# A change to a kernel

A Trainium2 kernel in Tile. Each change is traced through the code before it is run; then its result is given, and at the end why.

## The inputs

From the reference program:

~~~python
D_MODEL = 1024
BATCH = 1
SEQ = 256
DEPTH = 1
HEAD_DIM = 64
A_HEADS = 6
IDX_HEADS = 8
IDX_DIM = 64
A_TOPK_MAX = 256
A_Q_BLOCK = 128
B_SLOTS = 4
B_PATTERNS = ((128, 1), (512, 4), (2048, 16))
B_GROUPS = 3
B_PAD = 2048
B_Q_BLOCK = 64
C_HEADS = 6
C_BLOCK = 256
C_TOPK = 3
C_Q_CHUNK = 32
N_BUCKETS = 32
MAX_DISTANCE = 2048
N_BIAS_HEADS = A_HEADS + B_GROUPS * B_SLOTS + C_HEADS
D_FF = 4 * D_MODEL
PLE_DIM = 256
N_BRANCH = 3
ALPHA = (2 * DEPTH) ** 0.25
BETA = (8 * DEPTH) ** -0.25
LN_EPS = 1e-5
NEG = -1e30
IN_WIDTHS = (
    A_HEADS * HEAD_DIM, HEAD_DIM, HEAD_DIM,
    IDX_HEADS * IDX_DIM, IDX_DIM, IDX_HEADS,
    B_GROUPS * B_SLOTS * HEAD_DIM, B_SLOTS * HEAD_DIM, B_SLOTS * HEAD_DIM,
    C_HEADS * HEAD_DIM, C_HEADS * HEAD_DIM, C_HEADS * HEAD_DIM,
)
D_IN = sum(IN_WIDTHS)
SPLIT_POINTS = tuple(int(c) for c in np.cumsum(IN_WIDTHS)[:-1])
kernel_name = "hybrid_dsa_dilated_moba_deepnorm"
_drawn_inputs = setup_inputs
def setup_inputs(seed: int = 0) -> dict:
    key = jax.random.key(seed)
    ks = jax.random.split(key, 20)
    def nrm(k, shape, fan_in, gain=1.0):
        return jax.random.normal(k, shape, jnp.float32) * (gain * fan_in ** -0.5)
    def small(k, shape, s=0.02):
        return jax.random.normal(k, shape, jnp.float32) * s
    a_w = A_HEADS * HEAD_DIM
    b_w = B_SLOTS * HEAD_DIM
    c_w = C_HEADS * HEAD_DIM
    return {
        "x": jax.random.normal(ks[0], (BATCH, SEQ, D_MODEL), jnp.float32),
        "p": jax.random.normal(ks[1], (DEPTH, BATCH, SEQ, PLE_DIM), jnp.float32),
        "w_in": nrm(ks[2], (DEPTH, D_MODEL, D_IN), D_MODEL),
        "w_gate": nrm(ks[3], (DEPTH, D_MODEL, N_BRANCH * D_MODEL), D_MODEL),
        "w_br_a": nrm(ks[4], (DEPTH, a_w, D_MODEL), a_w, BETA),
        "w_br_b": nrm(ks[5], (DEPTH, b_w, D_MODEL), b_w, BETA),
        "w_br_c": nrm(ks[6], (DEPTH, c_w, D_MODEL), c_w, BETA),
        "w_out": nrm(ks[7], (DEPTH, D_MODEL, D_MODEL), D_MODEL, BETA),
        "ln1_g": 1.0 + small(ks[8], (DEPTH, D_MODEL)),
        "ln1_b": small(ks[9], (DEPTH, D_MODEL)),
        "w_up": nrm(ks[10], (DEPTH, D_MODEL, D_FF), D_MODEL, BETA),
        "w_down": nrm(ks[11], (DEPTH, D_FF, D_MODEL), D_FF, BETA),
        "w_ple_gate": nrm(ks[12], (DEPTH, D_MODEL, D_MODEL), D_MODEL),
        "w_ple": nrm(ks[13], (DEPTH, PLE_DIM, D_MODEL), PLE_DIM, BETA),
        "ln2_g": 1.0 + small(ks[14], (DEPTH, D_MODEL)),
        "ln2_b": small(ks[15], (DEPTH, D_MODEL)),
        "rel_bias": small(ks[16], (N_BUCKETS, N_BIAS_HEADS), 0.1),
    }
def setup_inputs(seed=0):
    import zlib
    import numpy as np
    out = dict(_drawn_inputs(seed))
    spreads = {}
    factors = {'ln1_g': 23.368,
     'ln1_b': 22.182,
     'ln2_g': 23.767,
     'ln2_b': 23.732,
     'rel_bias': 8.0,
     'p': 3.133,
     'w_ple_gate': 4.668,
     'w_ple': 3.118}
    for name, (base, spread) in spreads.items():
        noise = np.random.default_rng([zlib.crc32(name.encode()), seed]).standard_normal(out[name].shape)
        drawn = base * np.exp(spread * noise) if base else spread * noise
        out[name] = __import__('jax').numpy.asarray(drawn.astype(out[name].dtype))
    for name, factor in factors.items():
        out[name] = (out[name] * factor).astype(out[name].dtype)
    return out
~~~

## The kernel

This version passes the check below.

~~~python
import math
from contextlib import ExitStack
import numpy as np
import concourse.bass as bass
import concourse.tile as tile
from concourse import mybir
from concourse._compat import with_exitstack
F32 = mybir.dt.float32
F32R = mybir.dt.float32r
ALU = mybir.AluOpType
AF = mybir.ActivationFunctionType
AX = mybir.AxisListType
PSUM = bass.MemoryType.PSUM
DRAM = bass.MemoryType.DRAM
D = 1024
S = 256
KT = D // 128
DH = 64
N_BUCKETS = 32
MAX_DISTANCE = 2048
N_BIAS = 24
TOPK = 64
ALPHA = 2.0 ** 0.25
EPS = 1e-5
NEG = -1e30
GONE = -3e38
N_U = 384
AQ, AK, AV, IQ, IK, IW, BQ, BK, BV, CQ, CK, CV = (
    0, 384, 448, 512, 1024, 1088, 1096, 1864, 2120, 2376, 2760, 3144)
AHEAD = 4
FIRST = 4
DV = 640
EARLY = 6
TASKS = ("4 va 5 g 6 7 g 8 g g 9 g 10 11 g 12 g g vb g 13 14 g g 15 16 g g 17 18 g g "
         "19 g c 20 g c g c 21 g c g c g c g g g c c a a a a o o o o").split()
class Apart:
    def __init__(self, t, at):
        self.t, self.at = t, at
    def __getitem__(self, key):
        o = self.at[key[1].start // 128]
        return self.t[:, o:o + 128]
    def runs(self, a, b):
        i, end = a // 128, b // 128
        while i < end:
            j = i + 1
            while j < end and self.at[j] - self.at[j - 1] == self.at[i + 1] - self.at[i]:
                j += 1
            yield 128 * i, 128 * j
            i = j
    def view(self, a, b):
        i, n = a // 128, (b - a) // 128
        step = self.at[i + 1] - self.at[i] if n > 1 else 128
        t = self.t[:, self.at[i]:self.at[i] + n * step]
        return t.rearrange("p (k c) -> p k c", c=step)[:, :, 0:128]
def blocks(t, a, b):
    return (t.view(a, b) if isinstance(t, Apart) else
            t[:, a:b].rearrange("p (k c) -> p k c", c=128))
class Weights:
    def __init__(self, tc, raw, part):
        self.tc, self.nc = tc, tc.nc
        self.raw, self.part = raw, part
        self.units, self.done, self.parts, self.after = [], 0, {}, ()
        self.subs, self.copies, self.loads = [], [], []
    def add(self, src, n, hi=None, lo=None, stage=None, by="v", urgent=0, at=(0, 0)):
        i = len(self.units)
        self.units.append((src, n, hi, lo, stage, by, urgent, at))
        return i
    def _split(self, u):
        nc = self.nc
        src, n, hi, lo, r, by, _, at = self.units[u]
        if callable(src):
            r = src()
        elif r is None:
            r = self.raw.tile([128, 1024], F32, name="raw", tag="raw")[:, :n]
        if not callable(src):
            self.loads.append(nc.sync.dma_start(r, src).ins)
        if hi is None:
            hi = self.part.tile([128, 1088], F32R, name="whi", tag="whi")
            lo = self.part.tile([128, 1216], F32R, name="wlo", tag="wlo")
            hi, lo = (t[:, o:o + n] if isinstance(o, int) else Apart(t, o)
                      for t, o in zip((hi, lo), at))
        for a, b in hi.runs(0, n) if isinstance(hi, Apart) else ():
            i = nc.scalar.copy(blocks(hi, a, b), blocks(r, a, b))
        if not isinstance(hi, Apart):
            i = nc.scalar.copy(hi, r)
        self.copies.append(i.ins)
        if by == "d":
            nc.scalar.mul(lo, r, -1.0)
            self.subs.append(nc.gpsimd.dma_start(lo, r, accum_op=ALU.add).ins)
            self.parts[u] = (hi, lo)
            return
        c = n if by == "v" else by * n // 1024
        for e, c0, c1 in ((nc.vector, 0, c), (nc.gpsimd, c, n)):
            if not isinstance(lo, Apart):
                if c0 < c1:
                    x = slice(c0, c1)
                    i = e.tensor_tensor(lo[:, x], r[:, x], hi[:, x].bitcast(F32),
                                        op=ALU.subtract)
                continue
            for x in lo.runs(c0, c1):
                i = e.tensor_tensor(blocks(lo, *x), blocks(r, *x), blocks(hi, *x).bitcast(F32),
                                    op=ALU.subtract)
        self.subs.append(i.ins)
        self.parts[u] = (hi, lo)
    def get(self, i, ahead=AHEAD):
        while self.done <= min(i + ahead, len(self.units) - 1):
            with ExitStack() as held:
                held.enter_context(self.tc.high_priority(offset=self.units[self.done][6]))
                ins = self.after
                if self.units[self.done][2] is not None:
                    ins = (*ins, self.copies[-1], self.subs[-1])
                for x in ins:
                    held.enter_context(self.tc.issue_after(x))
                self._split(self.done)
            self.done += 1
        return self.parts.pop(i)
@with_exitstack
def hybrid_layer(ctx: ExitStack, tc: tile.TileContext, x0, xn, pT, wqk, wva, wvb, wg, wbc, wba,
                 wout, wup, wdn, wpg, wple, lnrow, rel, gone, out):
    nc = tc.nc
    pe, act, dve, pool = nc.tensor, nc.scalar, nc.vector, nc.gpsimd
    keep = ctx.enter_context(tc.tile_pool(name="keep", bufs=1))
    raw = ctx.enter_context(tc.tile_pool(name="raw", bufs=5))
    part = ctx.enter_context(tc.tile_pool(name="part", bufs=5))
    queries = ctx.enter_context(ExitStack())
    qpool = queries.enter_context(tc.tile_pool(name="q", bufs=8))
    dram = ctx.enter_context(tc.tile_pool(name="dr", bufs=1, space=DRAM))
    mm = ctx.enter_context(tc.tile_pool(name="mm", bufs=3, space=PSUM))
    banks = ctx.enter_context(tc.tile_pool(name="banks", bufs=1, space=PSUM))
    W = Weights(tc, raw, part)
    def turns(ids):
        while True:
            for i in ids:
                yield banks.tile([128, 512], F32, name=f"b{i}", tag=f"b{i}")
    ps_s, ps_t, ps_v, ps_a = turns((0, 1, 2)), turns((3,)), turns((4,)), turns((0, 1, 3, 2, 4))
    ident = keep.tile([128, 128], F32, name="ident")
    pool.memset(ident, 0.0)
    eye = pool.affine_select(ident, ident, pattern=[[-1, 128]], compare_op=ALU.not_equal, fill=1.0,
                             base=0, channel_multiplier=1)
    half = keep.tile([128, 1], F32, name="half")
    warm = keep.tile([128, 1], F32, name="warm")
    ph = keep.tile([128, 2, S], F32R, name="ph")
    pl = keep.tile([128, 2, S], F32R, name="pl")
    pool.memset(half, -0.5)
    with tc.high_priority(offset=1000):
        act.activation(warm, half, AF.Exp)
    t = banks.tile([128, 512], F32, name="b4", tag="b4")
    for _ in range(13):
        pe.transpose(t[:, 0:128], ident, ident)
    pin = tc.keep_in_program_order
    def prod(ps, a, b, first, last, hold=False, more=False, low=2):
        terms = [(0, 0), (0, 1)]
        terms.insert(low, (1, 0))
        for n, (x, y) in enumerate(terms):
            i = pe.matmul(ps, lhsT=a[x], rhs=b[y], start=first and n == 0, stop=last and n == 2,
                          skip_group_check=more)
            if hold and n == 0:
                pin(i)
        return i
    def wide(t, cs):
        h, o = cs.start // 512 * 512, cs.start % 512 // 2
        t = t[:, h:h + 512].rearrange("p (a c) -> p c a", a=2)
        return t[:, o:o + (cs.stop - cs.start) // 2]
    def pairs(ps):
        return ps.rearrange("p (c a) -> p c a", a=2)
    def inturn(t):
        return t.rearrange("p (a c) -> p c a", a=2)
    def order(ps):
        return ps.rearrange("p (c a) -> p a c", a=2)
    def halves(t):
        return t.rearrange("p (a c) -> p a c", a=2)
    def gemm(ps, units, xs, k=0, ahead=AHEAD):
        for u in units:
            hi, lo = W.get(u, ahead)
            for o in range(0, hi.shape[1], 128):
                prod(pairs(ps), (hi[:, o:o + 128], lo[:, o:o + 128]), xs[k], k == 0, k == len(xs) - 1,
                     low=TURN["g"][k])
                k += 1
    mid = ctx.enter_context(ExitStack())
    pm = mid.enter_context(tc.tile_pool(name="pm", bufs=1))
    one = ctx.enter_context(ExitStack())
    right = lambda n, b: one.enter_context(tc.tile_pool(name=n, bufs=b, side="right"))
    p1, k1, kp = (right(n, b) for n, b in (("p1", 1), ("k1", 2), ("kp", 3)))
    xh = p1.tile([128, KT, S], F32R, name="xh")
    xl = p1.tile([128, KT, S], F32R, name="xl")
    xs = [(inturn(xh[:, k]), inturn(xl[:, k])) for k in range(KT)]
    n_u = [0]
    G = pm.tile([128, 24, S], F32, name="G")
    early = G.rearrange("p i s -> p (i s)").rearrange("p (u c) -> p u c", c=1024)
    def add(*a, at=(0, 0), by=DV):
        i = n_u[0]
        n_u[0] += 1
        stage = early[:, i - 5] if 5 <= i < 5 + EARLY else None
        return W.add(*a, by=by if i < 58 or by == "d" else "v", at=at, stage=stage)
    LOW = {"g": (8, 168, 328, 488, 648, 776, 904, 1032), "c": (40, 200, 360, 520, 648),
           "a": (40, 200, 360, 520, 680, 840)}
    TURN = {"g": (0, 2, 1, 2, 2, 0, 1, 2), "c": (2, 0, 2, 1, 2), "a": (2, 1, 2, 2, 2, 0)}
    u_q = [[] for _ in range(FIRST)]
    u_g, u_bc, u_ba, u_out = [], [], [], []
    for t in TASKS:
        if t == "va":
            u_va = [add(wva[i], 656) for i in range(4)]
        elif t == "vb":
            u_vb = [add(wvb[i], 768, at=(56, 56)) for i in range(4)]
        elif t in "gcao":
            u, w, n = {"g": (u_g, wg, 1024), "c": (u_bc, wbc, 640), "a": (u_ba, wba, 768),
                       "o": (u_out, wout, 1024)}[t]
            u.append([add(w[len(u)], n, at=(40, LOW[t]) if t in LOW else (0, 0),
                          by=615 if t == "c" else DV)])
        else:
            u_q.append([add(wqk[int(t) - FIRST], 1024, at=(40, LOW["g"]))])
    def toeplitz(h0, step):
        t = tp.tile([128, 3, 256], F32, name="T", tag="T")
        for i in range(3):
            nc.sync.dma_start(t[:, i], bass.AP(
                tensor=tabd.tensor, offset=tabd.offset + (h0 + i * step) * N_U + 1,
                ap=[[1, 128], [1, 256]]))
        return t
    def natural(t, i, a, b):
        return t[:, i, 256 - b:256 - a][:, ::-1]
    pts = [p1.tile([128, 3, 2, 128], F32R, name=f"pt{i}") for i in range(2)]
    idx = p1.tile([128, 384], F32, name="idx")
    am = p1.tile([128, 384], F32, name="am")
    V = p1.tile([128, 2, 11, 128], F32R, name="V")
    iw = p1.tile([128, 2, 8], F32, name="iw")
    relt = pm.tile([128, 56], F32, name="gap")[0:N_BIAS, 0:N_BUCKETS]
    tab = am[0:N_BIAS]
    with tc.issue_after(eye.ins):
        pool.dma_start(relt, rel)
    far = idx[0:N_BIAS, 128:384]
    b = _buckets()
    ends = np.nonzero(np.diff(b, append=-1))[0] + 1
    with tc.issue_after(pool.tensor_copy(far[:, 0:16], relt[:, 0:16]).ins):
        pool.dma_start(tab, gone)
    for k, (n0, n1) in enumerate(zip(ends[15:-1], ends[16:])):
        pool.tensor_copy(far[:, n0:n1], relt[:, 16 + k:17 + k].to_broadcast([N_BIAS, n1 - n0]))
    pool.tensor_tensor(tab[:, 128:384], tab[:, 128:384], far, op=ALU.subtract)
    tabd = dram.tile([N_BIAS, N_U], F32, name="tabd")
    pool.dma_start(tabd, tab)
    pool.memset(idx, 0.0)
    pool.affine_select(idx[:, 0:128], idx[:, 0:128], pattern=[[-1, 128]], compare_op=ALU.is_ge,
                       fill=NEG, base=0, channel_multiplier=1)
    pool.affine_select(idx[:, 128:384], idx[:, 128:384], pattern=[[-1, 256]],
                       compare_op=ALU.is_ge, fill=NEG, base=128, channel_multiplier=1)
    QC = (slice(0, 128), slice(128, 384))
    def mmbank(shape):
        t = mm.tile([128, 512], F32, name="mm", tag="mm")
        return t[:, 0:256] if shape == 256 else t
    last = [None, None]
    banks_first = [False]
    def freed(*ins):
        if banks_first[0]:
            W.after = tuple(i.ins for i in ins)
        return ins[0].ins
    def q_pair(ps, scale=-0.125):
        q = qpool.tile([128, 2, S], F32R, name="q", tag="q")
        hi, lo, ps = halves(q[:, 0]), halves(q[:, 1]), order(ps)
        i = (act.mul(hi, ps, scale),
             dve.scalar_tensor_tensor(lo, ps, scale, hi.bitcast(F32), op0=ALU.mult,
                                      op1=ALU.subtract))
        freed(*i)
        last[:] = (x.ins for x in i)
        return q
    def k_pair(a, b=None):
        k = (kp if b is None else k1).tile([128, 2, S], F32R, name="k", tag="k")
        for d, ps in ((slice(0, 128), a),) if b is None else ((slice(0, 64), a),
                                                             (slice(64, 128), b)):
            hi, lo, ps = halves(k[d, 0]), halves(k[d, 1]), order(ps)
            freed(act.copy(hi, ps), dve.tensor_tensor(lo, ps, hi.bitcast(F32), op=ALU.subtract))
        return k
    n_g, n_c = [0], [0]
    def fill(what):
        for w in what:
            if w == "g":
                ps = mmbank(256)
                gemm(ps, u_g[n_g[0]], xs)
                freed(act.activation(halves(G[:, n_g[0]]), order(ps), AF.Tanh, scale=0.5))
                n_g[0] += 1
                continue
            f = n_c[0]
            n_c[0] += 1
            hi, lo = W.get(u_bc[f][0])
            ps = mmbank(512).rearrange("p (i s) -> p i s", i=2)
            for i, (k0, k1) in enumerate(((3, 5), (5, 8))):
                for k in range(k0, k1):
                    c = slice((k - 3) * 128, (k - 2) * 128)
                    prod(pairs(ps[:, i]), (hi[:, c], lo[:, c]),
                         (inturn(op[:, k, 0]), inturn(op[:, k, 1])), k == k0,
                         k == k1 - 1, low=TURN["c"][k - 3])
            g = G[:, 3 * f + 1:3 * f + 3]
            g, ps = ([halves(g[:, i]) for i in range(2)], [order(ps[:, i]) for i in range(2)])
            for i, o in ((1, ps[1]), (0, g[0])):
                dve.scalar_tensor_tensor(o, g[i], 1.0, ps[i], op0=ALU.add, op1=ALU.mult)
            freed(dve.tensor_tensor(g[0], g[0], ps[1], op=ALU.add))
    def feat(f, ahead=AHEAD):
        ps = mmbank(256)
        gemm(ps, u_q[f], xs, ahead=ahead)
        if f > 8:
            next(side, None)
        return ps
    def logits(k, *qs, hs=(1, 0)):
        ss = [next(ps_s if n < 3 else ps_t)[:, 0:384] for n in range(2 * len(qs))]
        with tc.high_priority(offset=500):
            for n, q in enumerate(qs):
                for b in ((0, 1), (1, 0))[n]:
                    c = slice(b * 128, (b + 1) * 128)
                    for i, (x, y) in enumerate(((1, 0), (0, 0), (0, 1))):
                        for h in hs:
                            d = slice(64 * h, 64 * h + 64)
                            m = pe.matmul(ss[2 * n + h][:, QC[b]], lhsT=q[d, x, c],
                                          rhs=k[d, y, 0:128 * (b + 1)], start=i == 0, stop=i == 2)
                            if b or n or i or h != hs[0]:
                                tc.keep_in_program_order(m)
        return ss
    op = pm.tile([128, 8, 2, S], F32R, name="op")
    def values(units, n, h0, heads, withiw):
        pss = [mmbank(512) for _ in range(2)]
        done = []
        for i in range(4):
            hi, lo = W.get(units[i], AHEAD - (i == 3))
            for j in range(2):
                k = 2 * i + j
                c = slice(j * n, (j + 1) * n)
                for b in range(2):
                    t = slice(b * 128, (b + 1) * 128)
                    done.append(prod(pairs(pss[b][:, :n]), (xh[:, k, t], xl[:, k, t]),
                                     (inturn(hi[:, c]), inturn(lo[:, c])),
                                     k == 0, k == KT - 1).ins)
        v_out(pss, n, h0, heads, withiw)
        return done
    def v_out(pss, n, h0, heads, withiw):
        for b in range(2):
            src = pss[b][:, :heads * DH].rearrange("p (h d) -> p h d", d=DH)
            if withiw:
                act.copy(iw[:, b], pss[b][:, heads * DH:n])
            freed(act.copy(V[:, b, h0:h0 + heads, 0:DH], src),
                  dve.tensor_tensor(V[:, b, h0:h0 + heads, DH:128], src,
                                    V[:, b, h0:h0 + heads, 0:DH].bitcast(F32), op=ALU.subtract))
    n_pt = [0]
    def attend(P, vh, o, h):
        pt = pts[n_pt[0] % 2]
        n_pt[0] += 1
        t = next(ps_t)[:, 0:384]
        for i in range(3):
            pe.transpose(t[:, 128 * i:128 * i + 128], P[:, 128 * i:128 * i + 128], ident)
        x = t.rearrange("p (b c q) -> p b q c", b=3, q=2)
        hi, lo = (pt[:, :, y].rearrange("p b (q c) -> p b q c", q=2) for y in range(2))
        act.copy(hi, x)
        dve.tensor_tensor(lo, x, hi.bitcast(F32), op=ALU.subtract)
        v = next(ps_v)
        for i, (b0, b1) in enumerate(((0, 2), (2, 3))):
            pe.matmul(v[:, 256 * i:].rearrange("p (m c q) -> p m c q", c=64, q=2), lhsT=V[:, i, vh],
                      rhs=pt[:, b0:b1].rearrange("p b a (q c) -> p (b a) c q", q=2),
                      start=i == 0, stop=i == 1)
        v = v.rearrange("p (b a t) -> p b a t", b=2, a=2)
        x = wk2.tile([64, 2, 2, 128], F32, name="ov", tag="ov")
        act.copy(x, v[64:128])
        dve.tensor_tensor(x, v[0:64], x, op=ALU.add)
        dve.tensor_tensor(o[64 * h:64 * h + 64].rearrange("p (b t) -> p b t", b=2), x[:, :, 0],
                          x[:, :, 1], op=ALU.add)
    def pair_out(o, kt):
        act.copy(op[:, kt, 0], o)
        dve.tensor_tensor(op[:, kt, 1], o, op[:, kt, 0].bitcast(F32), op=ALU.subtract)
    def scale_rows(P, den):
        r = sm.tile([128, 2], F32, name="r", tag="r")
        dve.reciprocal(r, den)
        for b in range(2):
            act.mul(P[:, QC[b]], P[:, QC[b]], r[:, b:b + 1])
    def head(s, t0, t1, vh, o, h):
        e = wk.tile([128, 384], F32, name="e", tag="e")
        mx = sm.tile([128, 2], F32, name="mx", tag="mx")
        den = sm.tile([128, 2], F32, name="den", tag="den")
        for b, t in enumerate((t0, t1)):
            dve.tensor_tensor_reduce(e[:, QC[b]], s[h][:, QC[b]], t, op0=ALU.add, op1=ALU.min,
                                     scale=1.0, scalar=-GONE, accum_out=mx[:, b:b + 1])
        for b in range(2):
            act.activation(e[:, QC[b]], e[:, QC[b]], AF.Exp, bias=mx[:, b:b + 1], scale=-1.0,
                           accum_out=den[:, b:b + 1])
        scale_rows(e, den)
        attend(e, vh, o, h)
    def slots(qs, k, Ts, vh, o, adds, two):
        es = [wk2.tile([128, 3, 384], F32, name="eb", tag="eb") for _ in range(2)]
        mxs = [sm.tile([128, 2, 3], F32, name="mxb", tag="mxb") for _ in range(2)]
        for g in range(3):
            if two and g == 0:
                s = logits(k, qs[1], qs[0])
                s, ss = s[2:], s[:2]
            else:
                s = ss if two and g == 1 else logits(k, qs[g])
            for h in range(2):
                for b, t in enumerate((natural(Ts[h], g, 128, 256), natural(Ts[h], g, 0, 256))):
                    dve.tensor_tensor_reduce(es[h][:, g, QC[b]], s[h][:, QC[b]], t, op0=ALU.add,
                                             op1=ALU.min, scale=1.0, scalar=-GONE,
                                             accum_out=mxs[h][:, b, g:g + 1])
        for h in range(2):
            e = es[h]
            m = sm.tile([128, 2], F32, name="mx", tag="mx")
            den = sm.tile([128, 2], F32, name="den", tag="den")
            dve.tensor_reduce(m, mxs[h], axis=AX.X, op=ALU.min)
            for b in range(2):
                act.activation(e[:, :, QC[b]], e[:, :, QC[b]], AF.Exp, bias=m[:, b:b + 1],
                               scale=-1.0, accum_out=den[:, b:b + 1])
            adds.tensor_tensor(e[:, 0], e[:, 0], e[:, 1], op=ALU.add)
            adds.tensor_tensor(e[:, 0], e[:, 0], e[:, 2], op=ALU.add)
            scale_rows(e[:, 0], den)
            attend(e[:, 0], vh + h, o, h)
    with ExitStack() as begin:
        st = begin.enter_context(tc.tile_pool(name="st", bufs=1, side="right"))
        sh = st.tile([128, KT, FIRST * 128], F32R, name="sh")
        st.tile([128, 32], F32, name="gap")
        sl = st.tile([128, KT, FIRST * 128], F32R, name="sl")
        st.tile([128, 16], F32, name="pad")
        g0 = G.rearrange("p i s -> p (i s)").rearrange("p (k c) -> p k c", k=KT)
        cut = [((0, 384), (384, 768)) if k == 0 else ((0, 768),) for k in range(KT)]
        with tc.high_priority(offset=1000):
            for k in range(KT):
                for i, (a, b) in enumerate(cut[k]):
                    e = nc.scalar if i else nc.sync
                    e.dma_start(g0[:, k, a:b], x0[k, :, a:b])
            for k in range(KT):
                act.copy(xh[:, k], g0[:, k, 0:S])
                for a, b in cut[k]:
                    a = max(a, S)
                    act.copy(sh[:, k, a - S:b - S], g0[:, k, a:b])
                dve.tensor_tensor(xl[:, k], g0[:, k, 0:S], xh[:, k].bitcast(F32), op=ALU.subtract)
                dve.tensor_tensor(sl[:, k], g0[:, k, S:], sh[:, k].bitcast(F32), op=ALU.subtract)
        first = [next(ps_s if f < 3 else ps_t)[:, 0:S] for f in range(FIRST)]
        for k in range(KT):
            for i, (w, x) in enumerate(((sh, xh), (sh, xl), (sl, xh))):
                for f in range(FIRST):
                    pe.matmul(pairs(first[f]), lhsT=w[:, k, 128 * f:128 * f + 128],
                              rhs=inturn(x[:, k]),
                              start=k == i == 0, stop=k == KT - 1 and i == 2)
        iq = [q_pair(ps, 0.125) for ps in first]
    tp, wk, wk2, sm = (right(n, b) for n, b in (("tp", 3), ("wk", 3), ("wk2", 2), ("sm", 6)))
    ps = feat(4)
    kI, kA = k_pair(ps[0:64], ps[0:64]), k_pair(ps[64:128], ps[64:128])
    done = values(u_va, 328, 0, 5, True)
    def visit(j, s):
        r = wk2.tile([128, 768], F32, name="ri", tag="eb")
        r = r.rearrange("p (h k) -> p h k", h=2)
        for h in range(2):
            with tc.issue_after(W.copies[10]) if j == 3 else ExitStack():
                act.activation(r[:, h], s[h], AF.Relu)
            n = 2 * j + h
            dve.scalar_tensor_tensor(idx[:, QC[1]], r[:, h, QC[1]], iw[:, 1, n:n + 1],
                                     idx[:, QC[1]], op0=ALU.mult, op1=ALU.add)
            act.mul(r[:, h, QC[0]], r[:, h, QC[0]], iw[:, 0, n:n + 1])
            pool.tensor_tensor(idx[:, QC[0]], idx[:, QC[0]], r[:, h, QC[0]], op=ALU.add)
        yield
    for j in range(4):
        if j % 2:
            s = s[2:]
        else:
            with tc.issue_after(done[14]):
                s = logits(kI, iq[j], iq[j + 1], hs=((1, 0), (0, 1))[j // 2])
        rows = visit(j, s)
        if j < 3:
            for _ in rows:
                pass
    def topk():
        for r in range(TOPK // 8):
            with tc.issue_after(last[1]):
                for b in range(2):
                    m8 = sm.tile([128, 8], F32, name="m8", tag="m8")
                    dve.max(m8, idx[:, QC[b]])
                    dve.match_replace(idx[:, QC[b]], in_to_replace=m8, in_values=idx[:, QC[b]],
                                      imm_value=GONE)
            yield
        dve.tensor_scalar(am, idx, -2e38, -NEG, op0=ALU.is_gt, op1=ALU.mult)
    side = topk()
    def opair():
        return wk2.tile([128, S], F32, name="o", tag="o")
    for j in range(2):
        ps = feat(5 + 4 * j, AHEAD - 1)
        k = k_pair(ps)
        fill("g")
        if j == 0:
            for _ in rows:
                pass
        qs = []
        for g in range(3):
            qs.append(q_pair(feat(6 + 4 * j + g)))
            if g:
                fill("g")
        o = opair()
        with tc.issue_after(W.loads[13]):
            Ts = [toeplitz(6 + 2 * j + h, 4) for h in range(2)]
        slots(qs, k, Ts, 1 + 2 * j, o, (pool, dve)[j], j == 0)
        pair_out(o, 3 + j)
        banks_first[0] = True
        fill("g")
    pr = tp.tile([128, 3, 256], F32, name="T", tag="T")[:, 0:2]
    nc.sync.dma_start(pr, pT)
    act.copy(ph, pr)
    dve.tensor_tensor(pl, pr, ph.bitcast(F32), op=ALU.subtract)
    values(u_vb, 384, 5, 6, False)
    fill("g")
    for j in range(3):
        ps = feat(13 + 2 * j)
        k = k_pair(ps)
        q = q_pair(feat(14 + 2 * j))
        s = logits(k, q)
        o = opair()
        for h in range(2):
            n = 2 * j + h
            if n % 3 == 0:
                T = toeplitz(18 + n, 1)
            head(s, natural(T, n % 3, 128, 256), natural(T, n % 3, 0, 256), 5 + n, o, h)
            fill("g")
        pair_out(o, 5 + j)
    for _ in side:
        pass
    T = None
    q = q_pair(feat(19))
    for j in range(3):
        s = logits(kA, q)
        o = opair()
        for h in range(2):
            n = 2 * j + h
            if n % 3 == 0:
                T = toeplitz(n, 1)
            ta = wk.tile([128, 384], F32, name="ta", tag="ta")
            with tc.issue_after(W.subs[-3]):
                pool.tensor_tensor(ta[:, 0:128], natural(T, n % 3, 128, 256), am[:, 0:128],
                                   op=ALU.add)
                pool.tensor_tensor(ta[:, 128:384], natural(T, n % 3, 0, 256), am[:, 128:384],
                                   op=ALU.add)
            head(s, ta[:, 0:128], ta[:, 128:384], 0, o, h)
            if h and j < 2:
                q = q_pair(feat(20 + j))
            fill("gc")
        pair_out(o, j)
    fill("gggcc")
    W.after = ()
    one.close()
    p2 = ctx.enter_context(tc.tile_pool(name="p2", bufs=1, side="right", reuse_waits="tile"))
    store = p2.tile([128, 14080], F32R, name="store")
    rows1 = p2.tile([128, 2, D], F32, name="rows1")
    p2.tile([128, 256], F32, name="gap")
    X = p2.tile([128, 2, D], F32, name="X", tag="X")
    PL = p2.tile([128, 2, D], F32, name="PL", tag="PL")
    p2.tile([128, 72], F32, name="pad")
    def row_load(t, i, e=act):
        e.dma_start(t, lnrow[i:i + 2].rearrange("r d -> (r d)").partition_broadcast(128)
                    .rearrange("p (r d) -> p r d", r=2))
    with tc.issue_after(W.loads[-1]):
        row_load(rows1, 0, nc.sync)
    wo = store[:, 0:8192].rearrange("p (k a c) -> p k a c", k=4, a=2)
    u_out = [u[0] for u in u_out]
    u_out += [add(wout[4 + i], 1024, wo[:, i, 0], wo[:, i, 1]) for i in range(4)]
    u_ple = [add(wple[i], 1024) for i in range(2)]
    u_pg = [add(wpg[i], 1024) for i in range(8)]
    UP = 64, 80
    u_up = [[add(wup[i], 1024, at=UP)] for i in range(32)]
    H = (slice(0, 512), slice(512, 1024))
    class Wide:
        def __init__(self, units, stat, cut=(H, H)):
            self.units, self.stat, self.cut, self.ws = units, stat, cut, {}
            self.acc = [[next(ps_a) for _ in H] for _ in range(2)]
        def get(self, k, ahead=AHEAD):
            if k not in self.ws:
                self.ws[k] = W.get(self.units[k], ahead)
        def go(self, acc, k, b, cs, first, last, hold=False, more=False):
            hi, lo = self.ws[k]
            prod(pairs(acc), self.stat(k, b), (wide(hi, cs), wide(lo, cs)), k == first, k == last,
                 hold, more)
        def step(self, k, ahead=AHEAD, bs=(0, 1), last=None, whole=None):
            self.get(k, ahead)
            for b in bs:
                for c, cs in enumerate(H):
                    end = (whole or len(self.units)) if cs in self.cut[b] else last
                    self.go(self.acc[b][c], k, b, cs, 0, end - 1)
        def finish(self, ks, done, spare):
            for k in ks:
                self.ws[k] = W.get(self.units[k], min(AHEAD, ks[-1] - k + spare))
            for b in range(2):
                for c, cs in enumerate(self.cut[b]):
                    whole = cs in H
                    acc = self.acc[b][c] if whole else mmbank(256)
                    for k in ks:
                        self.go(acc, k, b, cs, 0 if whole else ks[0], ks[-1])
                    done(b, c, acc)
    T2 = (slice(0, 128), slice(128, 256))
    mt, made = [], []
    def merge(p):
        hi, lo = W.get(u_ba[p][0])
        ps = mmbank(512).rearrange("p (f s) -> p f s", f=2)
        for f in range(2):
            for k in range(3):
                c = slice((3 * f + k) * 128, (3 * f + k + 1) * 128)
                prod(pairs(ps[:, f]), (hi[:, c], lo[:, c]),
                     (inturn(op[:, k, 0]), inturn(op[:, k, 1])), k == 0, k == 2,
                     low=TURN["a"][3 * f + k])
        g6 = G[:, 6 * p:6 * p + 6].rearrange("p (f i) s -> p f i s", f=2)
        g = g6[:, :, 0]
        for f in range(2):
            o = halves(g[:, f])
            dve.scalar_tensor_tensor(o, o, 1.0, order(ps[:, f]), op0=ALU.add, op1=ALU.mult)
        dve.tensor_tensor(g, g, g6[:, :, 1], op=ALU.add)
        for f in range(2):
            o = 8192 + 512 * (2 * p + f)
            m = store[:, o:o + 512].rearrange("p (a s) -> p a s", a=2)
            i = (act.mul(m[:, 0], g[:, f], 0.5),
                 dve.scalar_tensor_tensor(m[:, 1], g[:, f], 0.5, m[:, 0].bitcast(F32),
                                          op0=ALU.mult, op1=ALU.subtract))
            mt.append(m)
            made.append([x.ins for x in i])
    outp = Wide(u_out, lambda k, b: (mt[k][:, 0, T2[b]], mt[k][:, 1, T2[b]]))
    for p in range(4):
        merge(p)
    for k in range(4):
        W.after = made[5] if k == 3 else made[3][1:]
        outp.step(k)
    W.after = ()
    mid.close()
    queries.close()
    p3 = ctx.enter_context(tc.tile_pool(name="p3", bufs=1, reuse_waits="tile"))
    w2 = ctx.enter_context(tc.tile_pool(name="w2", bufs=2, reuse_waits="tile"))
    s2 = ctx.enter_context(tc.tile_pool(name="s2", bufs=4, reuse_waits="tile"))
    more = p3.tile([128, 4096], F32R, name="more")
    Y = p3.tile([128, 2, D], F32, name="Y")
    x1 = p3.tile([128, 2, KT, 2, 128], F32R, name="x1", tag="x1")
    with tc.issue_after(W.loads[-1]):
        nc.sync.dma_start(X, xn)
    st = {}
    def stats(y, b, c, n):
        if c == 0:
            st[b] = s2.tile([128, 3, 6], F32, name="st", tag="st")
        pin(dve.bn_stats(st[b][:, c], y))
        if c < n - 1:
            return None
        mv = s2.tile([128, 2], F32, name="mv", tag="mv")
        rs = s2.tile([128, 1], F32, name="rs", tag="rs")
        pin(dve.bn_aggr(mv, st[b][:, 0:n]))
        pin(dve.tensor_scalar(rs, mv[:, 1:2], EPS, None, op0=ALU.add))
        pool.tensor_tensor(rs, rs, half, op=ALU.pow)
        return mv, rs
    def norm1(dst, y, mr, rows, cs):
        return dve.scalar_tensor_tensor(dst, y, mr[0][:, 0:1], rows[:, 0, cs], op0=ALU.subtract,
                                        op1=ALU.mult)
    def norm2(dst, mr, rows, cs, src=None):
        return dve.scalar_tensor_tensor(dst, dst if src is None else src, mr[1], rows[:, 1, cs], op0=ALU.mult,
                                        op1=ALU.add)
    mr, pt = {}, {}
    def n1(b, c):
        pin(norm1(Y[:, b, H[c]], Y[:, b, H[c]], mr[b], rows1, H[c]))
    def n2(b, c):
        return pin(norm2(Y[:, b, H[c]], mr[b], rows1, H[c]))
    def ln1(b, c, acc):
        y = Y[:, b, H[c]]
        pin(dve.scalar_tensor_tensor(y, X[:, b, H[c]], ALPHA, acc, op0=ALU.mult, op1=ALU.add))
        if (b, c) == (1, 0):
            n2(0, 0)
        mr[b] = stats(y, b, c, 2)
        if (b, c) == (0, 1):
            n1(0, 0)
    def turn(b, c, ps):
        pt[b, c] = ps = ps.rearrange("p (k t) -> p k t", t=128)
        for k in range(4):
            pin(pe.transpose(ps[:, k], Y[:, b, (4 * c + k) * 128:(4 * c + k + 1) * 128], ident))
        return act.copy(x1[:, b, 4 * c:4 * c + 4, 0], ps)
    def low(b, c):
        k = slice(4 * c, 4 * c + 4)
        return pin(dve.tensor_tensor(x1[:, b, k, 1], pt[b, c], x1[:, b, k, 0].bitcast(F32),
                                     op=ALU.subtract))
    outp.finish((4, 5, 6, 7), ln1, 5)
    wp = [W.get(u, 0) for u in u_ple]
    for i in range(4):
        if i == 3:
            turn(0, 0, next(ps_a))
            low(0, 0)
        b, cs = i // 2, H[i % 2]
        t = slice(b * 128, (b + 1) * 128)
        ps = mmbank(512)
        for k in range(2):
            prod(pairs(ps), (ph[:, k, t], pl[:, k, t]), (wide(wp[k][0], cs), wide(wp[k][1], cs)),
                 k == 0, k == 1, True)
        act.mul(PL[:, b, cs], ps, 0.5)
    def ple(b, c, acc):
        sg = w2.tile([128, D], F32, name="sg", tag="a8")[:, 0:512]
        act.activation(sg, acc, AF.Tanh, scale=0.5)
        p = PL[:, b, H[c]]
        dve.scalar_tensor_tensor(p, sg, 1.0, p, op0=ALU.add, op1=ALU.mult)
        dve.scalar_tensor_tensor(acc, Y[:, b, H[c]], ALPHA, p, op0=ALU.mult, op1=ALU.add)
    pg = Wide(u_pg, lambda k, b: (x1[:, b, k, 0], x1[:, b, k, 1]))
    def gate(k, b, c):
        pg.get(k, 0)
        pg.go(pg.acc[b][c], k, b, H[c], 0, 7, True)
    def split(k, *after):
        W.after = after
        pg.get(k, 0)
    n1(1, 0)
    n2(1, 0)
    n1(0, 1)
    gate(0, 0, 0)
    gate(0, 0, 1)
    gate(1, 0, 0)
    i0 = turn(1, 0, mmbank(512))
    i1 = low(1, 0)
    gate(1, 0, 1)
    split(2, i1.ins)
    def some(k, b, c, terms):
        for x, y in terms:
            pin(pe.matmul(pairs(pg.acc[b][c]), lhsT=pg.stat(k, b)[x], rhs=wide(pg.ws[k][y], H[c]),
                          start=False, stop=False))
    for c in range(2):
        some(2, 0, c, ((0, 0), (1, 0)))
    for k in range(2):
        for c in range(2):
            gate(k, 1, c)
    n2(0, 1)
    n1(1, 1)
    i1 = n2(1, 1)
    split(3, i1.ins)
    split(4, i1.ins)
    for c in range(2):
        some(2, 0, c, ((0, 1),))
    for c in range(2):
        gate(2, 1, c)
    i0 = [turn(b, 1, mmbank(512)) for b in range(2)]
    i1 = [low(b, 1) for b in range(2)]
    W.after = i0[1].ins, i1[1].ins
    pg.get(5)
    W.after = ()
    for k in range(3, 8):
        pg.step(k)
    for b in range(2):
        for c in range(2):
            ple(b, c, pg.acc[b][c])
    SEQ = ((0, 1), 2, 3, 6, (4, 5), 7, (8, 9), 10, (11, 12), 13, (14, 15), 16, (17, 18), 19,
           (20, 21), 22, 23, 24, 25)
    LATE = range(26, 32)
    PAIRS = [k for k in SEQ if isinstance(k, tuple)]
    hT, at, room = {}, 0, 0
    for k in (*SEQ, *LATE):
        i = PAIRS.index(k) if k in PAIRS else -1
        n = 512 if i < 0 else 1792
        if i in (0, 1):
            t = p2.tile([128, 2048], F32R, name=("X", "PL")[i], tag=("X", "PL")[i])[:, 0:n]
        elif i in (2, 3) or k == 2:
            t = more[:, room:room + n]
            room += n
        else:
            t = store[:, at:at + n]
            at += n
        hT[k] = t.rearrange("p (a c) -> p a c", a=2)
    assert at <= 14080 and room <= 4096
    wr, wt = {}, {}
    def load(i):
        wr[i] = r = xr[:, i % 2] if i else p3.tile([128, 2, D], F32, name="rows", tag="rows")
        k1, k2 = PAIRS[i]
        nc.sync.dma_start(r[:, 0], wdn[k1])
        for h in range(2):
            nc.sync.dma_start(r[:, 1, H[h]], wdn[k2, :, H[1 - h]])
    def form(i):
        t = p3.tile([128, 2, D], F32, name="rows", tag="rows") if i % 2 else Y
        wt[i] = t = t.rearrange("p b d -> p (b d)")
        r = wr[i].rearrange("p b d -> p (b d)")
        yield dve.tensor_tensor(t[:, 0:1024], r[:, 512:1536], r[:, 0:1024], op=ALU.subtract)
        yield dve.tensor_tensor(r[:, 512:1024], r[:, 1024:1536], t[:, 0:512], op=ALU.subtract)
        yield dve.tensor_tensor(t[:, 1024:1536], r[:, 1536:2048], r[:, 512:1024],
                                op=ALU.subtract)
    def last_part(i):
        if 0 < i < len(PAIRS) - 2:
            later.append(i + 2)
        return wt[i][:, 1024:1536]
    later = []
    u_dn, steps = {}, {}
    for k in (*SEQ, *LATE):
        if k in PAIRS:
            i = PAIRS.index(k)
            u_dn[k] = [add(f, n) for f, n in (
                (lambda i=i: wr[i][:, 1], 1024), (lambda i=i: wt[i][:, 0:1024], 1024),
                (lambda i=i: wr[i][:, 0], 1024), (lambda i=i: last_part(i), 512))]
        elif k < 30:
            u_dn[k] = [add(wdn[k], 1024, by="d" if k in (26, 27) else DV)]
    for i in range(1, len(PAIRS)):
        behind = u_dn[PAIRS[i - 1]][1:] if i > 1 else u_dn[2] + u_dn[3] + u_dn[6]
        for n, u in enumerate(behind):
            steps[u] = i, n
    going = {}
    def relu2(dst, ps):
        dve.tensor_reduce(dst, ps.rearrange("p a t b -> p b t a"), axis=AX.X, op=ALU.add)
        act.activation(dst, dst, AF.Relu)
        act.activation(dst, dst, AF.Square)
    half_of = {k: p for p in PAIRS for k in p}
    a8 = spare = None
    for f in range(32):
        if f == 16:
            with tc.issue_after(W.loads[-1]):
                load(0)
            with tc.issue_after(W.subs[-1]):
                for _ in form(0):
                    pass
        ps = mmbank(512).rearrange("p (a t b) -> p a t b", a=2, b=2)
        hi, lo = W.get(u_up[f][0])
        cs = [slice(k * 128, (k + 1) * 128) for k in range(KT)]
        for k, c in enumerate(cs):
            pe.matmul(ps, lhsT=hi[:, c], rhs=x1[:, :, k].rearrange("p b a t -> p a t b"),
                      start=k == 0, stop=False)
        for k, c in enumerate(cs):
            pe.matmul(ps[:, 0], lhsT=lo[:, c], rhs=x1[:, :, k, 0].rearrange("p b t -> p t b"),
                      start=False, stop=k == KT - 1)
        if f not in half_of:
            spare = f % 2 == 0
            q = (p3.tile([128, 2, 128], F32, name="q1", tag="q1") if spare else
                 w2.tile([128, 8, 128], F32, name="a8", tag="a8")[:, 0:2])
            relu2(q, ps)
            q = q.rearrange("p b t -> p (b t)")
            act.copy(hT[f][:, 0], q)
            dve.tensor_tensor(hT[f][:, 1], q, hT[f][:, 0].bitcast(F32), op=ALU.subtract)
            continue
        j = half_of[f].index(f)
        if j == 0:
            a8 = w2.tile([128, 8, 128], F32, name="a8", tag="a8")
        relu2(a8[:, 2 * j:2 * j + 2], ps)
        if j == 0:
            continue
        a21, a11, a22, a12, *sums = (a8[:, j] for j in range(8))
        pool.tensor_tensor(sums[0], a21, a22, op=ALU.add)
        pool.tensor_tensor(sums[1], sums[0], a11, op=ALU.subtract)
        pool.tensor_tensor(sums[2], a11, a21, op=ALU.subtract)
        pool.tensor_tensor(sums[3], a12, sums[1], op=ALU.subtract)
        h = hT[half_of[f]]
        q = a8[:, 1:8].rearrange("p j t -> p (j t)")
        act.copy(h[:, 0], q)
        dve.tensor_tensor(h[:, 1], q, h[:, 0].bitcast(F32), op=ALU.subtract)
    xr = p3.tile([128, 2, 2, D], F32, name="xr", tag="x1")
    for i in (1, 2):
        load(i)
    P = {2: pg.acc[1][0], 3: pg.acc[1][1], 4: pg.acc[0][0], 8: pg.acc[0][1], 7: next(ps_a)}
    P.update((i, mmbank(512)) for i in (5, 1, 6))
    fresh = {1, 5, 6, 7}
    def onto(i, a, b, end=False):
        prod(pairs(P[i]), a, b, i in fresh, end, more=True)
        fresh.discard(i)
    def weights(u):
        n = W.done
        w = W.get(u, min(AHEAD, u_dn[25][0] - u))
        while later:
            load(later.pop(0))
        for n in range(n, W.done):
            if n in steps:
                with tc.issue_after(W.subs[n]):
                    next(going.setdefault(steps[n][0], form(steps[n][0])))
        return w
    def plain(k, w, ids, end=False):
        for i in ids:
            b, c = {2: (1, 0), 3: (1, 1), 4: (0, 0), 8: (0, 1)}[i]
            t, cs = slice(128 * b, 128 * b + 128), H[c]
            onto(i, (hT[k][:, 0, t], hT[k][:, 1, t]), (wide(w[0], cs), wide(w[1], cs)), end)
    TERMS = ((2, 2, 1), (3, 6, 0)), ((7, 5, 1), (5, 3, 0)), ((1, 0, 0), (6, 4, 1)), ((4, 1, 0),)
    for k in SEQ[:-2]:
        if k not in PAIRS:
            plain(k, weights(u_dn[k][0]), (4, 8, 3, 2) if k == 23 else (3, 2, 4, 8), k == 23)
            continue
        for u, terms in zip(u_dn[k], TERMS):
            hi, lo = weights(u)
            for i, a, c in terms:
                a = slice(128 * a, 128 * a + 128)
                onto(i, (hT[k][:, 0, a], hT[k][:, 1, a]), (wide(hi, H[c]), wide(lo, H[c])),
                     k == PAIRS[-1] and i in (1, 5, 6, 7))
    def plus(o, a, b):
        return dve.tensor_tensor(o, a, b, op=ALU.add).ins
    rows2 = p3.tile([128, 2, D], F32, name="rows", tag="rows")
    row_load(rows2, 2)
    p1, p5, v2, v3 = (Y[:, i // 2, H[i % 2]] for i in range(4))
    v = w2.tile([128, D], F32, name="a8", tag="a8")
    v4, v35 = (v[:, h] for h in H)
    act.copy(p1, P[1])
    act.copy(p5, P[5])
    plus(v2, P[6], p1)
    plus(v3, P[7], v2)
    summed = plus(P[4], P[4], v3)
    plus(v35, v3, p5)
    plus(P[8], P[8], v35)
    plus(v4, v2, p5)
    w24 = [W.get(u_dn[k][0], 25 - k) for k in (24, 25)]
    for k, w in zip((24, 25), w24):
        plain(k, w, (3, 2), k == 25)
    plus(P[2], P[2], p1)
    CUT = H, (H[0], slice(512, 768), slice(768, 1024))
    ends = [mmbank(256) for _ in CUT[1][1:]]
    for i, acc in enumerate(ends):
        c = slice(256 * i, 256 * i + 256)
        plus(acc, P[3][:, c], v4[:, c])
    for i in (4, 8):
        for k, w in zip((24, 25), w24):
            plain(k, w, (i,))
    def ln2(b, c, acc):
        cs = CUT[b][c]
        mr = stats(acc, b, c, len(CUT[b]))
        if c < len(CUT[b]) - 1:
            return
        rows = out[b * 128:(b + 1) * 128]
        parts = list(zip(CUT[b], accs[b]))
        for h, p in parts[1:2] + parts[0:1] + parts[2:]:
            norm1(p, p, mr, rows2, h)
        if b:
            h, p = parts.pop(1)
            act.mul(X[:, 1, h], p, mr[1])
            pool.tensor_tensor(X[:, 1, h], X[:, 1, h], rows2[:, 1, h], op=ALU.add)
            nc.scalar.dma_start(rows[:, h], X[:, 1, h])
        for h, p in parts:
            norm2(X[:, b, h], mr, rows2, h, p)
            nc.sync.dma_start(rows[:, h], X[:, b, h])
    xw = p3.tile([128, 2, 2, D], F32R, name="xw", tag="x1")
    for i in range(2):
        u_dn[30 + i] = [add(wdn[30 + i], 1024, xw[:, i, 0], xw[:, i, 1])]
    X = p2.tile([128, 2, D], F32, name="X", tag="X")
    W.after = summed,
    ws = {k: W.get(u_dn[k][0], min(AHEAD, 31 - k)) for k in LATE}
    accs = (P[4], P[8]), (P[2], *ends)
    for b in range(2):
        t = slice(128 * b, 128 * b + 128)
        for c, cs in enumerate(CUT[b]):
            for k in LATE:
                hi, lo = ws[k]
                prod(pairs(accs[b][c]), (hT[k][:, 0, t], hT[k][:, 1, t]), (wide(hi, cs), wide(lo, cs)),
                     False, k == 31, more=True)
            ln2(b, c, accs[b][c])
def _buckets():
    n = np.arange(S)
    nf = np.maximum(n, 1).astype(np.float32)
    half = N_BUCKETS // 2
    large = half + (np.log(nf / np.float32(half)) / np.float32(math.log(MAX_DISTANCE / half))
                    * np.float32(N_BUCKETS - half)).astype(np.int32)
    return np.where(n < half, n, np.minimum(large, N_BUCKETS - 1))
def _gone():
    t = np.zeros((N_BIAS, N_U), np.float32)
    d = np.arange(N_U) - 128
    t[:, d < 0] = -NEG
    for g, (win, dil) in enumerate(((128, 1), (512, 4), (2048, 16))):
        t[6 + 4 * g:10 + 4 * g, (d < 0) | (d > win) | (d % dil != 0)] = -NEG
    return t
def _cols(w, cols):
    w = w[:, cols]
    n = w.shape[1] // 128
    kt = w.shape[0] // 128
    return w.reshape(kt, 128, n, 128).transpose(2, 1, 0, 3).reshape(n, 128, kt * 128)
def _layout(x, p, w_in, w_gate, w_br_a, w_br_b, w_br_c, w_out, ln1_g, ln1_b, w_up, w_down,
            w_ple_gate, w_ple, ln2_g, ln2_b, rel_bias):
    x = x[0]
    w_in = w_in[0]
    ar = lambda o, n: np.arange(o, o + n)
    pair = lambda base, j: ar(base + 128 * j, 128)
    iq = np.concatenate([pair(IQ, j) for j in range(4)])
    feats = []
    feats.append(np.concatenate([ar(IK, 64), ar(AK, 64)]))
    for j in range(2):
        feats.append(pair(BK, j))
        feats += [ar(BQ + g * 256 + j * 128, 128) for g in range(3)]
    for j in range(3):
        feats += [pair(CK, j), pair(CQ, j)]
    feats += [pair(AQ, j) for j in range(3)]
    va = np.concatenate([ar(AV, 64), ar(BV, 256), ar(IW, 8)])
    vb = ar(CV, 384)
    def turns(w, n=512):
        m = len(w)
        return w.reshape(m, -1, n // 2, 2).transpose(0, 1, 3, 2).reshape(m, -1)
    def moving(w, j):
        n = w.shape[1]
        w = turns(w, n)
        kt = w.shape[0] // 128
        return w.reshape(kt // j, j, 128, n).transpose(0, 2, 1, 3).reshape(kt // j, 128, j * n)
    gate = np.concatenate([ar(b * D + f * 128, 128) for f in range(8) for b in range(3)])
    br = np.concatenate([w_br_a[0], w_br_b[0], w_br_c[0]], axis=0)
    br = _cols(br, np.arange(D))
    arrays = {
        "x0": np.concatenate([x.T.reshape(KT, 128, S), w_in[:, iq].reshape(KT, 128, 512)], axis=2),
        "xn": x.reshape(2, 128, D).transpose(1, 0, 2),
        "pT": p[0, 0].T.reshape(2, 128, S).transpose(1, 0, 2),
        "wqk": _cols(w_in, np.concatenate(feats)),
        "wva": moving(w_in[:, va], 2),
        "wvb": moving(w_in[:, vb], 2),
        "wg": _cols(w_gate[0], gate),
        "wbc": br[:, :, 384:],
        "wba": br[:, :, :384].reshape(4, 2, 128, 384).transpose(0, 2, 1, 3).reshape(4, 128, 768),
        "wout": turns(w_out[0]).reshape(8, 128, D),
        "wup": _cols(w_up[0], np.arange(4 * D)),
        "wdn": turns(w_down[0]).reshape(32, 128, D),
        "wpg": turns(w_ple_gate[0]).reshape(8, 128, D),
        "wple": turns(w_ple[0]).reshape(2, 128, D),
        "lnrow": np.stack([ln1_g[0], ln1_b[0], ln2_g[0], ln2_b[0]]),
        "rel": rel_bias.T,
        "gone": _gone(),
    }
    return {n: np.ascontiguousarray(a) for n, a in arrays.items()}
def kernel(**inputs):
    import concourse.bacc as bacc
    from concourse.bass_utils import run_bass_kernel_spmd
    laid = _layout(**{n: np.asarray(a) for n, a in inputs.items()})
    nc = bacc.Bacc("TRN2", target_bir_lowering=False, num_devices=1)
    arrays, args = {}, []
    for n, a in laid.items():
        arrays[f"in_{n}_dram"] = a
        args.append(nc.dram_tensor(f"in_{n}_dram", a.shape, F32, kind="ExternalInput").ap())
    args.append(nc.dram_tensor("out_0_dram", (S, D), F32, kind="ExternalOutput").ap())
    with tile.TileContext(nc, schedule_with_timeline_sim=True) as tc:
        hybrid_layer(tc, *args)
    r = run_bass_kernel_spmd(nc, [arrays], core_ids=[0])
    return np.asarray(r.results[0]["out_0_dram"]).reshape(1, S, D)
~~~

## The check

Each version is built for the chip and then run in the instruction-level simulator with its race detector on. The run must end, and the outputs must be finite and agree with the reference within bounds. A version can fail by a data race, a semaphore race, a deadlock, NaN or inf, wrong values, a read of memory that it has not written, or a refusal by the build. The simulator fills memory that was never written with NaN and refuses most reads of bytes that still belong to an earlier tile. Tile gives a tile its slot at its first write; tiles of one tag take their slots in the order in which the code first writes them, while other ready work may be reordered; a deadlock over slots is found when the kernel is built. The race detector takes semaphore waits and drains, with what follows from them, as order. Queue order serves between TensorE's matmuls and transposes, except in the row-tile case below; on another engine it does not order a compute instruction's write after an earlier compute instruction's read, whatever the distance. It also counts as data races, when nothing orders them, two engines on one PSUM bank and 32-partition quadrant, reads included; two matmuls from different row tiles of one tiling mode into one bank and quadrant; and two Pool instructions in which different Q7 cores both read or both write the same 16 partitions, the cores being counted from each operand's start partition. A wait on an engine's compute instruction covers its earlier compute instructions. Most reads of SBUF or PSUM bytes last written under another tensor's name are refused, padding included.

## Change 1, to the kernel above

~~~diff
--- before.py
+++ after.py
@@ -536,7 +536,7 @@
     one.close()
     p2 = ctx.enter_context(tc.tile_pool(name="p2", bufs=1, side="right", reuse_waits="tile"))
     store = p2.tile([128, 14080], F32R, name="store")
-    rows1 = p2.tile([128, 2, D], F32, name="rows1")
+    rows1 = p2.tile([128, 2, D], F32, name="rows1", tag="rows1")
     p2.tile([128, 256], F32, name="gap")
     X = p2.tile([128, 2, D], F32, name="X", tag="X")
     PL = p2.tile([128, 2, D], F32, name="PL", tag="PL")
@@ -728,8 +728,8 @@
     for b in range(2):
         for c in range(2):
             ple(b, c, pg.acc[b][c])
-    SEQ = ((0, 1), 2, 3, 6, (4, 5), 7, (8, 9), 10, (11, 12), 13, (14, 15), 16, (17, 18), 19,
-           (20, 21), 22, 23, 24, 25)
+    SEQ = ((0, 1), 2, (3, 4), 5, (6, 7), 8, (9, 10), 11, (12, 13), 14, (15, 16), 17, (18, 19), 20,
+           (21, 22), 23, 24, 25)
     LATE = range(26, 32)
     PAIRS = [k for k in SEQ if isinstance(k, tuple)]
     hT, at, room = {}, 0, 0
@@ -738,6 +738,8 @@
         n = 512 if i < 0 else 1792
         if i in (0, 1):
             t = p2.tile([128, 2048], F32R, name=("X", "PL")[i], tag=("X", "PL")[i])[:, 0:n]
+        elif i == 4:
+            t = p2.tile([128, 2048], F32R, name="rows1", tag="rows1")[:, 0:n]
         elif i in (2, 3) or k == 2:
             t = more[:, room:room + n]
             room += n
@@ -770,15 +772,15 @@
     for k in (*SEQ, *LATE):
         if k in PAIRS:
             i = PAIRS.index(k)
-            u_dn[k] = [add(f, n) for f, n in (
-                (lambda i=i: wr[i][:, 1], 1024), (lambda i=i: wt[i][:, 0:1024], 1024),
-                (lambda i=i: wr[i][:, 0], 1024), (lambda i=i: last_part(i), 512))]
+            u_dn[k] = [add(f, n, by=by) for f, n, by in (
+                (lambda i=i: wr[i][:, 1], 1024, "d" if i else DV), (lambda i=i: wt[i][:, 0:1024], 1024, DV),
+                (lambda i=i: wr[i][:, 0], 1024, DV), (lambda i=i: last_part(i), 512, DV))]
         elif k < 30:
-            u_dn[k] = [add(wdn[k], 1024, by="d" if k in (26, 27) else DV)]
+            u_dn[k] = [add(wdn[k], 1024)]
     for i in range(1, len(PAIRS)):
-        behind = u_dn[PAIRS[i - 1]][1:] if i > 1 else u_dn[2] + u_dn[3] + u_dn[6]
-        for n, u in enumerate(behind):
-            steps[u] = i, n
+        behind = u_dn[PAIRS[i - 1]][1:] if i > 1 else u_dn[2] * 2 + u_dn[PAIRS[1]][0:1]
+        for u in behind:
+            steps.setdefault(u, []).append(i)
     going = {}
     def relu2(dst, ps):
         dve.tensor_reduce(dst, ps.rearrange("p a t b -> p b t a"), axis=AX.X, op=ALU.add)
@@ -841,9 +843,9 @@
         while later:
             load(later.pop(0))
         for n in range(n, W.done):
-            if n in steps:
+            for i in steps.get(n, ()):
                 with tc.issue_after(W.subs[n]):
-                    next(going.setdefault(steps[n][0], form(steps[n][0])))
+                    next(going.setdefault(i, form(i)))
         return w
     def plain(k, w, ids, end=False):
         for i in ids:
~~~

### Trace

1. The diff, hunk by hunk.
   - `rows1` gets an explicit `tag="rows1"` in pool `p2` (8 KiB per partition).
   - `SEQ` gets 8 pairs instead of 7, with other numbers: (0,1), (3,4), (6,7), (9,10), (12,13), (15,16), (18,19), (21,22).
   - `elif i == 4` puts the activations `hT[(12, 13)]` in a second tile of tag `rows1`.
   - The first unit of each pair but the first gets `by="d"`; units 26 and 27 lose it. This touches `wlo`, the Pool DMA queue and `W.subs`.
   - `steps` becomes lists of pair numbers. Pair 1 is formed behind unit 2 (twice) and the first unit of (3,4).
   - `weights` walks those lists.

2. Does `SEQ` still cover 0..25 once? The pairs give 16 numbers; the singles 2, 5, 8, 11, 14, 17, 20, 23, 24, 25 give 10. The total is 26, none repeated, and `LATE` gives 26..31. `SEQ[:-2]` still drops 24 and 25, and 23 is still its last entry. So `k == 23` puts the stop on P[4], P[8], P[3], P[2], and `k == PAIRS[-1]`, now (21,22), on 1, 5, 6, 7, each of which occurs once with that index in `TERMS`.

3. Space for `hT`. Pairs 0 and 1 go to X and PL, each 2048 wide for 1792. Pair 4 goes to `rows1`. `more` holds k=2 (512) and pairs 2 and 3 (3584): 4096, exactly its size. `store` holds pairs 5, 6, 7 (5376) and 9 singles plus 6 late ones (15 × 512 = 7680): 13056, under the assert's 14080. No tile grew; [128,2048] F32R equals [128,2,1024] F32 in bytes.

4. Is `rows1` still wanted when `hT[(12, 13)]` is first written? Its readers are `n1` and `n2`, the last being `i1 = n2(1, 1)`, traced before `ple`. The new tile is first written at f=13 by `act.copy(h[:, 0], q)`. The tag has one slot, so that write waits for the old tile's accessors, and Tile emits those waits. Later matmuls read only h[:,0] and h[:,1], 896 columns each; the two writes `act.copy(h[:, 0], q)` and the subtraction into `h[:, 1]` cover both. Columns 1792..2047 are never read. This closes.

5. PL for (3,4): first written at f=4, against f=5 before. PL's last reader is the second `scalar_tensor_tensor` in `ple`, traced before the up loop. X for (0,1) is unchanged; its later tile (`X = p2.tile(...)`) comes after all products of (0,1) are traced. Closed.

6. `a8` and `q1` in the up loop. Each pair is consecutive in f, so the tile taken at j=0 is still `a8` at j=1. Singles 5, 11, 17, 23 and 25 are odd and take an `a8` tile; even ones take `q1`. For f=5 the tile of (3,4) is already fully traced. Two buffers of `a8` suffice, since no tile outlives its pair.

7. Unit order; let U be the last up unit. (0,1) is U+1..U+4, unit 2 is U+5, (3,4) is U+6..U+9, 5 is U+10, (6,7) is U+11..U+14, 8 is U+15. After the up loop, `W.done` is U+5, with `wr[0]` and `wt[0]` present from f=16. Then:
   - `weights(U+1)` splits U+5; `steps[U+5] = [1, 1]` runs two steps of `form(1)`, which needs `wr[1]`, given by `for i in (1, 2): load(i)`.
   - `weights(U+2)` splits U+6 from `wr[1][:, 1]`; then step 3 of `form(1)`.
   - `weights(U+3)` splits U+7 from `wt[1][:, 0:1024]`, already formed; then `form(2)` step 1.
   - `weights(U+4)` splits U+8 from `wr[1][:, 0]`, already rewritten by step 2; `form(2)` step 2.
   - `weights(U+5)` splits U+9 through `last_part(1)`, which queues load 3; load 3 follows, then `form(2)` step 3.

   Each source is made before its split. Each generator is advanced exactly three times for three yields, so no `StopIteration`.

8. A middle trip: U+12 starts `form(3)`, reading `wr[3]`, loaded after U+9; it takes a new `rows` tile. The former one, `wt[1]`, was last read at U+9. `form(2)` overwrites Y from U+7, after the reads of `wt[0]` at U+2 and U+4. The end: `0 < i < len(PAIRS) - 2` gives i = 1..5 and loads 3..7, so every pair has its data. Pair 7 is odd, so `wt[7]` lies in `rows` rather than Y. `rows2` takes that tag afterwards, all of (21,22)'s units having been split, and p1, p5, v2, v3 take Y after `wt[6]`. At k=23 the look-ahead is min(4, 2), ending at unit 25, as `w24` expects.

9. The "d" path with a callable source: `r = src()` is `wr[i][:, 1]`, then `act.copy(hi, r)`, `nc.scalar.mul(lo, r, -1.0)` and `nc.gpsimd.dma_start(lo, r, accum_op=ALU.add)`. Does lo become zero? The multiply writes F32R, so lo is the rounded -r, that is -hi; the addition leaves r - hi. The accumulating and casting DMA must come from GpSimd, as the Trainium skill's DMA page states, and it does. Source and destination are [128,1024] with contiguous rows.

10. Could `form` or the next load change `r` under that DMA? `form(i)` writes `r[:, 512:1024]`, which belongs to `wr[i][:, 0]`; the DMA reads flat 1024..2047. `load(i+2)` overwrites the same half of `xr`, a write after a DMA read that Tile orders with a semaphore. The skill warns that nothing holds an accumulate's destination between read and write. The only earlier writer of lo is the ScalarE multiply, and the only reader is TensorE; both are tracked on tile `wlo`.

11. `issue_after(W.subs[n])` at n = U+6 names a DMA on Pool, while `form(1)` issues VectorE work. The edge applies only to instructions on that engine, so no edge arises; the data dependencies remain. A cycle? Load 3 waits on U+6..U+8, whose `whi`/`wlo` slots are freed by the matmuls of U+1..U+3, all earlier in the code. Later loads follow the same backwards pattern.

12. Units 26 and 27 now use VectorE like 28 and 29. `add(wdn[k], 1024)` takes DV, turned to "v" since i is past 58. `subs` still gets one entry per unit, so indexing holds.

13. Numbers: `TERMS` does not depend on k, and `load` uses `wdn[k1]` and `wdn[k2]` of the same pair whose `hT` is read. One more seven-product pair adds a little fp32 rounding only.

14. Nothing found fails. The riskiest new access is the accumulating DMA reading `wr[i][:, 1]` beside `form` and the reload; it closes by the disjoint range `r[:, 512:1024]` and the tracked `xr` tile. Next is the reuse of `rows1`, closed by `n2(1, 1)` lying before `SEQ`. The forecast is a pass, with small doubt over numeric bounds and scheduling.

Verdict before the run: it passes the check (chance of passing: 85 in 100).

### Result

The version passed the check. It also gave the right result on a Trainium2 chip.

## Why change 1 passed

A near version read memory that it had not written, or went out of bounds:

~~~text
RuntimeError: Attempt to read data for sbuf tensor rows_4463 (id: 553) accessed memory that's potentially conflicting with
  - rows_3978 (line 753, id: 491)
~~~

From that version to this one:

~~~diff
--- before.py
+++ after.py
@@ -779,7 +779,7 @@
             u_dn[k] = [add(wdn[k], 1024)]
     for i in range(1, len(PAIRS)):
-        behind = u_dn[PAIRS[i - 1]][1:] if i > 1 else u_dn[2] + u_dn[PAIRS[1]][0:2]
-        for n, u in enumerate(behind):
-            steps[u] = i, n
+        behind = u_dn[PAIRS[i - 1]][1:] if i > 1 else u_dn[2] * 2 + u_dn[PAIRS[1]][0:1]
+        for u in behind:
+            steps.setdefault(u, []).append(i)
     going = {}
     def relu2(dst, ps):
@@ -844,7 +844,7 @@
             load(later.pop(0))
         for n in range(n, W.done):
-            if n in steps:
+            for i in steps.get(n, ()):
                 with tc.issue_after(W.subs[n]):
-                    next(going.setdefault(steps[n][0], form(steps[n][0])))
+                    next(going.setdefault(i, form(i)))
         return w
     def plain(k, w, ids, end=False):
~~~

The tight place is `form(1)`, whose three yields must all run before unit U+9 reads `wt[1][:, 1024:1536]` through `last_part(1)` (U is the last up unit). Only unit 2, U+5, lies between the two pairs. Here `u_dn[2] * 2 + u_dn[PAIRS[1]][0:1]` gives steps 1 and 2 behind U+5 and step 3 behind U+6, and `setdefault(u, []).append(i)` keeps both entries. `form(2)` uses U+7, U+8 and U+9, so nothing collides.

The near version placed `form(1)` at U+5, U+6 and U+7 with `steps[u] = i, n`. Pair 2's list, `u_dn[PAIRS[1]][1:]`, also starts at U+7 and overwrote that entry. Step 3 of `form(1)`, the write of `t[:, 1024:1536]`, was never emitted, yet U+9 still read those bytes.

The message refuses a read of `rows_4463` for conflict with `rows_3978`. Line 753 is the tile call in `load`, so `rows_3978` is `wr[0]`; `rows_4463` is `wt[1]`, the next tile of tag `rows` in the one-buffer pool `p3`. The rule is the checker's: most reads of bytes last written under an earlier tile are refused, and this one is. The kernel before the change was safe because `u_dn[2] + u_dn[3] + u_dn[6]` shares no unit with `u_dn[PAIRS[1]][1:]`.

The trace in hindsight. The forecast was right. Step 7 decided it: it ran `steps` from U+5 to U+9 and found that "Each generator is advanced exactly three times for three yields", which is what the near version lost. Step 11 is false in "Load 3 waits on U+6..U+8": `wr[1]` is read by U+6, U+8 and the steps of `form(1)`, while U+7 reads `wt[1]`. The later reasoning does not depend on it. The pass settles for the checker the reuse of `rows1`, the accumulating DMA beside the reload, and the slot order; the chip run gave the right result too.

To carry over. When pieces of deferred work are keyed to units of a stream and the order of the stream changes, list the keys of neighbouring groups and check that no plain assignment overwrites one, then count that every write is emitted before its read.
